# A change to a kernel

A Trainium2 kernel in raw Bass. Each change is traced through the code before it is run; then its result is given, and at the end why.

## The inputs

From the reference program:

~~~python
D_MODEL = 1024
BATCH = 1
SEQ = 512
DEPTH = 2
HEAD_DIM = 64
A_HEADS = 8
A_KV_HEADS = 2
B_GROUPS = ((128, 1), (512, 4), (2048, 16))
B_HEADS_PER_GROUP = 4
B_HEADS = len(B_GROUPS) * B_HEADS_PER_GROUP
GRID_W = 64
ROPE_THETA = 10000.0
Q_BLOCK = 128
N_EXPERTS = 16
N_GROUPS = 4
EXPERTS_PER_GROUP = N_EXPERTS // N_GROUPS
TOP_K = 2
D_EXPERT = 256
LN_EPS = 1e-5
RMS_EPS = 1e-6
DN_ALPHA = (2.0 * DEPTH) ** 0.25
DN_BETA = (8.0 * DEPTH) ** -0.25
A_Q = A_HEADS * HEAD_DIM
A_KV = A_KV_HEADS * HEAD_DIM
B_W = B_HEADS * HEAD_DIM
B_OUT = B_HEADS_PER_GROUP * HEAD_DIM
N_IN = A_Q + 2 * A_KV + 3 * B_W + 2 * D_MODEL
IN_SPLITS = (A_Q, A_Q + A_KV, A_Q + 2 * A_KV, A_Q + 2 * A_KV + B_W,
             A_Q + 2 * A_KV + 2 * B_W, A_Q + 2 * A_KV + 3 * B_W)
EPS = 1e-6
D_FF = 4 * D_MODEL
N_EVEN = (DEPTH + 1) // 2
N_ODD = DEPTH // 2
CHUNK = 128
BLOCK_Q = 128
REL_BUCKETS = 32
REL_MAX_DIST = 128
N_BIAS_HEADS = 8
SSD_D_INNER = D_MODEL
SSD_HEAD_DIM = 64
SSD_GROUPS = 4
def setup_inputs(seed=0):
    out = dict(first_inputs(seed))
    for name, value in second_inputs(seed + 1).items():
        if name != "x":
            out[name + "_2"] = value
    return out
def setup_inputs(seed=0):
    import zlib
    import numpy as np
    out = dict(_drawn_inputs(seed))
    spreads = {}
    factors = {'b_ada': 3.191,
     'q_norm_g': 8.0,
     'k_norm_g': 21.918,
     'router_bias': 2.669,
     'e_conv_b_2': 5.899,
     'e_D_2': 16.072,
     'o_sinks_2': 8.0}
    for name, (base, spread) in spreads.items():
        noise = np.random.default_rng([zlib.crc32(name.encode()), seed]).standard_normal(out[name].shape)
        drawn = base * np.exp(spread * noise) if base else spread * noise
        out[name] = jnp.asarray(drawn.astype(out[name].dtype))
    for name, factor in factors.items():
        out[name] = (out[name] * factor).astype(out[name].dtype)
    return out
~~~

## The kernel

This version passes the check below. Parts that the changes do not touch are left out, as marked.

~~~python
import itertools
import math
from contextlib import ExitStack, contextmanager
import numpy as np
import concourse.bass as bass
from concourse import mybir
F32 = mybir.dt.float32
F32R = mybir.dt.float32r
ALU = mybir.AluOpType
ACT = mybir.ActivationFunctionType
AX = mybir.AxisListType.X
P = 128
S = 512
NT = S // P
D = 1024
KD = D // P
# ... lines 17 to 23 left out
N_EXP, EPG, D_EXP = 16, 4, 256
SIDE = 128
BLOCKS = (2 * S + N_EXP * (P - 1)) // P
# ... lines 27 to 30 left out
HALF = 2048
# ... lines 32 to 34 left out
BIAS_W = 640
# ... lines 36 to 47 left out
def stage(nc, names):
    nc.reset_free_semaphores(sorted(nc.free_semaphores))
    with ExitStack() as c:
        sems = [c.enter_context(nc.semaphore(fresh(n))) for n in names.split()]
# ... lines 52 to 56 left out
def bcast(ap, axis, n):
    u = ap.unsqueeze(axis)
    return u.to_broadcast([n if i == axis else d for i, d in enumerate(u.shape)])
def chain(pe, out, lhs, rhs, ks, first=True, last=True):
    for i, k in enumerate(ks):
        mm = pe.matmul(out, lhs(k), rhs(k), start=first and i == 0, stop=last and i == len(ks) - 1)
# ... lines 63 to 70 left out
def warm_up(k, pe, bank, n=12):
    for _ in range(n):
        pe.matmul(k.ps[:, bank, 0:P], k.ident[:], k.ident[:], start=True, stop=True)
class Weights:
# ... lines 75 to 77 left out
        self.landed, (self.high, self.low, self.read) = sems[0:2], sems[2:5]
# ... lines 79 to 86 left out
    def split_high(self, act, u, i, dmas, words=HALF):
        act.wait_ge(self.landed[i], dmas)
        act.wait_ge(self.read, 2 * u + i + 1)
        self.k.nc.scalar.copy(self.k.parts[0][:, i, 0:words], self.k.ring[:, i, 0:words]).then_inc(self.high, 1)
    def start_low(self, pool):
        pool.nop().then_inc(self.low, 2)
    def split_low(self, pool, u, i, words=HALF):
        pool.wait_ge(self.high, 2 * u + i + 1)
        self.k.nc.gpsimd.tensor_tensor(self.k.parts[1][:, i, 0:words], self.k.ring[:, i, 0:words],
                                       self.k.parts[0][:, i, 0:words].bitcast(F32), ALU.subtract).then_inc(self.low, 1)
# ... lines 97 to 105 left out
    def low_ready(self, pe, u, i):
        pe.wait_ge(self.low, 2 * u + i + 3)
# ... lines 108 to 111 left out
    def part(self, a, i, kt, n):
        return self.k.parts[a][:, i, 0:kt * n].rearrange("p (k n) -> p k n", k=kt)
def pair_of(nc, c, name, shape, side=None):
    return tuple(c.enter_context(nc.sbuf_tensor(fresh(name + e), shape, F32R, side=side)) for e in ("_hi", "_lo"))
def constants():
# ... lines 117 to 151 left out
    hot = np.zeros((33, BIAS_W), f)
# ... lines 153 to 170 left out
class Core:
    def __init__(self, nc, c, A, K):
        self.nc, self.A, self.K = nc, A, K
        sb = lambda n, s: c.enter_context(nc.sbuf_tensor(fresh(n), s, F32))
        self.x = sb("x_res", [P, NT, D])
        self.ring = sb("ring", [P, 2, HALF])
        self.parts = tuple(c.enter_context(nc.sbuf_tensor(n, [P, 2, HALF], F32R)) for n in ("w_hi", "w_lo"))
        self.ident = sb("ident_sb", [P, P])
        self.mod = sb("mod", [P, 48])
        self.cond = sb("cond", [P, 2, KD])
        self.ps = c.enter_context(nc.psum_tensor("ps", [P, 8, 512], F32))
# ... lines 182 to 191 left out
        self.scratch = nc.dram_tensor("scratch", [4 * S * D], F32, kind="Internal").ap()
# ... lines 193 to 204 left out
    for part, others in ((0, (0, 1)), (1, (0,))):
# ... lines 206 to 213 left out
def feature_unit(k, pe, W, hT, u, b, before=None):
# ... lines 215 to 228 left out
def start_up(k, x_source, w, b):
    nc, A = k.nc, k.A
    with ExitStack() as c:
        craw = c.enter_context(nc.sbuf_tensor(fresh("craw"), [P, 2, KD], F32))
        slots = c.enter_context(nc.sbuf_tensor(fresh("first_slots"), [P, 4, KD, 512], F32))
        acc = c.enter_context(nc.sbuf_tensor(fresh("first_acc"), [P, 4, 512], F32))
        H = 8
        hot, rel = c.enter_context(nc.sbuf_tensor(fresh("hot"), [33, BIAS_W], F32)), c.enter_context(nc.sbuf_tensor(fresh("rel"), [33, H], F32))
# ... lines 237 to 298 left out
class SideColumns:
    NAMES = "cols0_landed cols1_landed cols_sum cols_step"
    COUNT = 12
    def __init__(self, k, c, sems, which, width):
        self.k, self.which, self.width = k, which, width
        self.landed, (self.sum, self.step) = sems[0:2], sems[2:4]
        self.slots = c.enter_context(k.nc.sbuf_tensor(fresh("cols_slots"), [P, 2, KD, width], F32))
        self.acc = c.enter_context(k.nc.sbuf_tensor(fresh("cols_acc"), [P, self.COUNT * width], F32))
# ... lines 307 to 311 left out
    def work(self, dve, s, i, round_, at):
        V, slot, acc, cond = self.k.nc.vector, self.slots[:, i], self.acc[:, bass.ds(at, self.width)], self.k.cond[:, self.which, :]
# ... lines 314 to 319 left out
class Handover:
    NAMES = ("row_landed rows_made row_out tile_done y_out half_sq y_sum y_root x_added x_sq x_root in_made turned high_out low_out "
             "gate_out hand_step")
    def __init__(self, k, c, sems, y, out, xn, junk, sums=None, gains=None, rows=None, whole=False, late_rows=None):
        sb = lambda name, s: c.enter_context(k.nc.sbuf_tensor(fresh(name), s, F32))
        self.k, self.y, self.out, self.xn, self.junk, self.sums, self.gains, self.whole = k, y, out, xn, junk, sums, gains, whole
# ... lines 326 to 335 left out
        ps = self.k.ps
# ... lines 337 to 360 left out
        for r, bank in zip((4, 5), self.gate_banks()):
# ... lines 362 to 406 left out
    def high(self, act, t):
# ... lines 408 to 419 left out
        V, y, x = self.k.nc.vector, self.y[:, t, :], self.k.x[:, t, :]
# ... lines 421 to 424 left out
    def modulate(self, dve, t, link):
        V, xn = self.k.nc.vector, self.xn[:, t % 2, :]
# ... lines 427 to 447 left out
def by_tile(k, pe, W, u, hand, src, kt):
    half = kt // 2
    wv = [[W.part(a, i, half, 512) for a in range(2)] for i in range(2)]
    def part(t, i):
        for a, others in ((0, (0, 1)), (1, (0,))):
            (W.low_ready if a else W.high_ready)(pe, u, i)
            for q in range(half):
                for o in others:
                    mm = pe.matmul(k.ps[:, 4 + t, :], src[o][:, half * i + q, t * P:(t + 1) * P], wv[i][a][:, q, :],
                                   start=i == 0 and a == 0 and q == 0 and o == 0, stop=i == 1 and a == 1 and q == half - 1)
        return mm
# ... lines 459 to 556 left out
class Heads:
    NAMES = "start_done gated sq_made ms_made rooted y_made turned high_out low_out head_step"
    def __init__(self, k, c, sems, src, out, nh, before=None, after=None, column=None, row=None, squares=None):
        sb = lambda name, s: c.enter_context(k.nc.sbuf_tensor(fresh(name), s, F32))
        self.k, self.src, self.out, self.nh, self.before, self.after, self.column, self.row = k, src, out, nh, before, after, column, row
# ... lines 562 to 593 left out
        V, y, m = self.k.nc.vector, self.src[:, t, :], self.ms[:, t, :]
# ... lines 595 to 599 left out
        ins = V.tensor_tensor(self.per_head(y), self.per_head(y), bcast(m, 2, D // self.nh), ALU.mult)
# ... lines 601 to 613 left out
    def high(self, act, t):
# ... lines 615 to 621 left out
    def low(self, dve, t):
        dve.wait_ge(self.high_out, t + 1)
        V, cols = self.k.nc.vector, slice(t * P, (t + 1) * P)
        lo, hi = self.out[1][:, :, cols], self.out[0][:, :, cols].bitcast(F32)
# ... lines 626 to 629 left out
def norm_projection(k, w, y, first, heads, ahead, next_ahead, hand_of=None):
    nc = k.nc
    half = KD // 2
    with ExitStack() as c:
# ... lines 634 to 638 left out
        y_done, row_in = sems[15:17]
        hand, mod = hand_of(c, sems[17:]) if hand_of is not None else (None, None)
        row = None
        if hand is not None:
            y_done = hand.y_out
# ... lines 644 to 678 left out
        def _(pe):
            pe.nop().then_inc(W.read, 2)
            wv = [[W.part(a, i, half, 512) for a in range(2)] for i in range(2)]
            def part(t, i):
                pe.wait_ge(H.high_out, t + 1)
                W.high_ready(pe, 0, i)
                for a, o in ((0, 0), (0, 1), (1, 0)):
                    if o:
                        pe.wait_ge(H.low_out, t + 1)
                    if a:
                        W.low_ready(pe, 0, i)
                    for q in range(half):
                        mm = pe.matmul(k.ps[:, t, :], out[o][:, half * i + q, t * P:(t + 1) * P], wv[i][a][:, q, :],
                                       start=i == 0 and a == 0 and o == 0 and q == 0, stop=i == 1 and a == 1 and q == half - 1)
                return mm
# ... lines 694 to 805 left out
class SidePieces:
# ... lines 807 to 809 left out
    def __init__(self, k, c, sems, which, src, dst, slots=4):
# ... lines 811 to 813 left out
        self.slots = c.enter_context(k.nc.sbuf_tensor(fresh("pieces"), [P, self.n, self.ROWS, self.WIDTH], F32))
        self.acc = c.enter_context(k.nc.sbuf_tensor(fresh("piece_sums"), [P, 2, self.WIDTH], F32))
# ... lines 816 to 824 left out
    def work(self, dve, j):
        V, (s, r) = self.k.nc.vector, divmod(j, self.EACH)
        slot, acc, cond = self.slots[:, j % self.n], self.acc[:, s % 2, :], self.k.cond[:, self.which(s), :]
# ... lines 828 to 849 left out
        sb = lambda n_, s: c.enter_context(k.nc.sbuf_tensor(fresh(n_), s, F32))
# ... lines 851 to 879 left out
        V, k, n, nr, bcol, out = self.k.nc.vector, self.k, self.n, self.nr, self.bcol, self.out
# ... lines 881 to 892 left out
        sb = lambda n, s, t=F32: c.enter_context(k.nc.sbuf_tensor(fresh(n), s, t))
        self.k = k
        self.wr, self.wp = sb("wr", [P, KD, N_EXP]), pair_of(k.nc, c, "wr", [P, KD, N_EXP])
        self.rb, self.before = sb("rb", [P, N_EXP]), sb("before_sb", [P, 4, 4])
# ... lines 897 to 908 left out
        V = self.k.nc.vector
# ... lines 910 to 917 left out
def norm_to_hT(k, out, rms, eps, scale, shift, affine=None, store=None, src=None, mod=None, router=None, ahead=None, reload=None):
# ... lines 919 to 922 left out
    with ExitStack() as c:
        sb = lambda n, s: c.enter_context(nc.sbuf_tensor(fresh(n), s, F32))
        xn = k.ring[:].rearrange("p b n -> p (b n)").rearrange("p (t d) -> p t d", t=NT)
# ... lines 926 to 959 left out
        def _(dve):
# ... lines 961 to 1014 left out
            for q in range(KD):
                dve.wait_ge(high_out, q + 1)
                hi, lo = out[0][:, q, :].bitcast(F32), out[1][:, q, :]
# ... lines 1018 to 1105 left out
    U = len(plan)
# ... lines 1107 to 1109 left out
        sb = lambda n, s: c.enter_context(nc.sbuf_tensor(fresh(n), s, F32))
# ... lines 1111 to 1271 left out
def order_v0(k, v0c, v0):
    n = BG * (HD + 1)
    back = k.scratch[0:S * n]
# ... lines 1275 to 1291 left out
def attention(k, groups, loads=(), space=None, late=(), ahead=None, warm=12, round_at=None):
    nc = k.nc
    with ExitStack() as c:
        sb = lambda n, s: c.enter_context(nc.sbuf_tensor(fresh(n), s, F32))
        pr, sc, pT = space[0][:, 0:3], space[1][:, 0:3], (space[0][:, 3], space[1][:, 3])
        bank = (0, 1, 6, 7)
# ... lines 1298 to 1366 left out
        def _(act):
# ... lines 1368 to 1391 left out
            for i in range(N + 1):
# ... lines 1393 to 1398 left out
                if v >= 0 and by_act[v]:
# ... lines 1400 to 1402 left out
                    nc.scalar.copy(pT[v % 2], k.ps[:, 2 + v % 2, :]).then_inc(t_act, 1)
# ... lines 1404 to 1462 left out
def branches(k, w_in, wa, wb, wo, hT, T, tail_of, sums, b, g1, g2, ahead, w_side):
# ... lines 1464 to 1468 left out
    with ExitStack() as c:
        sb = lambda n, s: c.enter_context(nc.sbuf_tensor(fresh(n), s, F32))
# ... lines 1471 to 1476 left out
        (block, *sems, gate_out, moved, rows_landed, rows_done, rows_out, f_in, f_done, ob_done, t_done, o_high, o_low,
# ... lines 1478 to 1484 left out
        U = [T["U0"][:], T["U12"][:, :, 0], T["U12"][:, :, 1]]
# ... lines 1486 to 1525 left out
        def _(act):
            def split(u, i):
                W.split_high(act, u, i, 16 * (u + 1) if u < 4 else 64 + 32 * (u - 3), 1536 if u >= 4 else HALF)
            def transposed_high(q):
                act.wait_ge(t_done, q + 1)
                nc.scalar.copy(oT[0][:, q, :], k.ps[:, q % 4, :]).then_inc(o_high, 1)
            act.nop().then_inc(W.high, 1)
# ... lines 1533 to 1548 left out
            for h in range(4):
                for m in (2 * h, 2 * h + 1):
                    act.wait_ge(pair_sum, m + 1)
                    nc.scalar.copy(mT[0][:, m, :], tmp[:, 0, m % 2, :]).then_inc(m_high, 1)
# ... lines 1553 to 1558 left out
        def _(pe):
# ... lines 1560 to 1569 left out
            def heads_a(i):
# ... lines 1571 to 1573 left out
                for q in range(4):
                    for t in range(NT):
                        mm = pe.transpose(k.ps[:, q, t * P:(t + 1) * P], T["oa"][:, t, q * P:(q + 1) * P], k.ident[:])
                    mm.then_inc(t_done, 1)
# ... lines 1578 to 1586 left out
            for q in range(2):
# ... lines 1588 to 1590 left out
                mm.then_inc(t_done, 1)
# ... lines 1592 to 1608 left out
        def _(dve):
# ... lines 1610 to 1651 left out
            def low_of(q):
                dve.wait_ge(o_high, q + 1)
                V.tensor_tensor(oT[1][:, q, :], k.ps[:, q % 4, :], oT[0][:, q, :].bitcast(F32), ALU.subtract).then_inc(o_low, 1)
# ... lines 1655 to 1661 left out
            def merge_low(m):
                dve.wait_ge(m_high, m + 1)
                V.tensor_tensor(mT[1][:, m, :], tmp[:, 0, m % 2, :], mT[0][:, m, :].bitcast(F32), ALU.subtract).then_inc(merged, 1)
# ... lines 1665 to 1680 left out
def out_projection(k, hT, wo, g1, affine, scale, shift, router, early, ahead):
    nc = k.nc
    with ExitStack() as c:
        sb = lambda n, s: c.enter_context(nc.sbuf_tensor(fresh(n), s, F32))
        more = pair_of(nc, c, "w_out_more", [P, 2, HALF])
        gb, xn, exact, tmp = sb("gb", [P, 2, D]), sb("x_normed", [P, 2, D]), sb("modulated", [P, 2, D]), sb("tmp_o", [P, 2, 512])
# ... lines 1687 to 1695 left out
        part = lambda n, a, i: (k.parts, more)[n][a][:, i, :]
# ... lines 1697 to 1714 left out
        def _(pe):
            def product_of(t, n):
                o = k.ps[:, 2 * t + n, :]
                w = [[part(n, a, i).rearrange("p (k n) -> p k n", k=4) for i in range(2)] for a in range(2)]
                for i in range(2):
                    pe.wait_ge(high, 2 * n + i + 1)
# ... lines 1721 to 1754 left out
        def _(act):
            def split_high(n, i):
                if n:
                    act.wait_ge(landed[i], 16)
                else:
                    act.wait_ge(k.ahead[i], ahead)
                nc.scalar.copy(part(n, 0, i), raw(n, i)).then_inc(high, 1)
# ... lines 1762 to 1770 left out
            def modulate(t):
# ... lines 1772 to 1780 left out
                nc.scalar.copy(hT[0][:, :, tile(t)], u).then_inc(high_out, 1)
            act.nop().then_inc(high, 1)
# ... lines 1783 to 1796 left out
        def _(dve):
            link = Link(dve, step)
            V = nc.vector
            def split_low(n, i):
                dve.wait_ge(high, 2 * n + i + 1)
                V.tensor_tensor(part(n, 1, i), raw(n, i), part(n, 0, i).bitcast(F32), ALU.subtract).then_inc(low, 1)
# ... lines 1803 to 1830 left out
            def low_part(t):
                if t in by_scalar:
                    dve.wait_ge(high_out, by_scalar.index(t) + 1)
                V.tensor_tensor(hT[1][:, :, tile(t)], in_blocks(t), hT[0][:, :, tile(t)].bitcast(F32), ALU.subtract).then_inc(low_out, 1)
# ... lines 1835 to 1873 left out
class BlockUnits:
# ... lines 1875 to 1880 left out
        self.place = {u: s for s, u in enumerate(self.order)}
    def read(self, kind, b):
        return self.place[kind, b] + 1
    def slot(self, s):
        return s % RAW
    def turn(self, s):
        return (s - RAW) // RAW + 1
    def previous(self, s):
# ... lines 1889 to 1895 stand in the diff
        self.k, self.wg, self.wu = k, wg, wu
        self.raw_sep, self.yb, self.xb = sb("raw_sep", [P, 2, HALF]), sb("y_block", [P, 2, D]), sb("x_block", [P, 2, D])
        self.units = BlockUnits()
    def first(self, s):
        return self.raw_sep[:, s, :] if s < 2 else (self.xb, self.yb)[s - 2][:].rearrange("p b n -> p (b n)")
# ... lines 1901 to 1905 left out
def moe(k, l, hT, wg, wu, wd, grow, router, early):
    nc = k.nc
    G = N_EXP // EPG
    U = BlockUnits()
    with ExitStack() as c:
# ... lines 1911 to 1917 stand in the diff
        sel = sb("sel_r", [P, NT * G, EPG])
        gt, eq = sb("gt_r", [P, NT * G, EPG, EPG]), sb("eq_r", [P, NT * G, EPG, EPG])
        top = sb("top_r", [P, NT * G, EPG])
        grp, gm, den = sb("grp_r", [P, NT, G]), sb("gm_r", [P, NT, G]), sb("den_r", [P, NT])
        nb, start, shift = sb("nb_r", [P, N_EXP]), sb("start_r", [P, N_EXP]), sb("shift_r", [P, N_EXP])
        slot = sb("slot_r", [P, NT, N_EXP])
        pick, total = sb("pick_r", [P, 2, NT]), sb("total_r", [P, NT])
        rows = sb("rows_r", [P, 2, NT], mybir.dt.int32)
        of_f, of = sb("of_f", [P, BLOCKS - N_EXP]), sb("of_r", [P, BLOCKS - N_EXP], mybir.dt.int32)
# ... lines 1927 to 1933 stand in the diff
        raw = lambda s: early.first(s) if s < RAW else raw_sep[:, U.slot(s), :] if U.slot(s) < 2 else k.ring[:, U.slot(s) - 2, :]
        def part(a, s):
            q = s % PARTS
            if q < 2:
# ... lines 1938 to 1951 stand in the diff
        NB = BLOCKS
        def low_ready(eng, s):
            eng.wait_ge(low_dve, s + 1)
        @block.sync
        def _(sp):
            expert = {b: b for b in range(N_EXP)}
            def x_rows(b):
                if b >= DIRECT + 2:
                    sp.wait_ge(t_done, b - 1)
                sp.dma_start(xb[:, b % 2, :], k.slots_x[b * P:(b + 1) * P, :]).then_inc(x_landed[b % 2], 16)
            for s, (kind, b) in enumerate(U.order):
                if s < RAW:
                    continue
                if s == RAW + 2:
                    sp.wait_ge(scattered, 128 * l + 128)
                    low_ready(sp, 2)
                    x_rows(DIRECT)
                    x_rows(DIRECT + 1)
                    sp.wait_ge(of_done, 1)
                if U.previous(s) is not None:
                    low_ready(sp, U.previous(s))
                if kind == "A" and N_EXP <= b + 1 < NB:
                    n = b + 1 - N_EXP
                    expert[b + 1] = bass.ds(sp.value_load(of[0:1, n:n + 1], min_val=0, max_val=N_EXP - 1), 1)
                e, dst, done = expert[b] if b >= N_EXP else slice(b, b + 1), raw(s), raw_landed[U.slot(s)]
                if kind == "C":
# ... lines 1978 to 1985 left out
        def _(pool):
            pool.wait_ge(rows_done, 1)
            for t in range(NT):
                pool.wait_ge(x_rows_out, t + 1)
                for i in range(2):
                    nc.gpsimd.indirect_dma_start(k.slots_x, bass.IndirectOffsetOnAxis(rows[:, i, t:t + 1], 0), xn[:, t, :], None).then_inc(scattered, 16)
            low_ready(pool, len(U.order) - 1)
            for i in range(2):
                pool.wait_ge(y_stored[i], 16 * ((NB + 1 - i) // 2))
# ... lines 1995 to 1999 left out
        def _(pe):
# ... lines 2001 to 2008 left out
            def rows_back(t):
                if t >= 2:
                    pe.wait_ge(x_rows_out, t - 1)
                for q in range(KD):
# ... lines 2013 to 2015 left out
                    if q == KD - 1:
                        mm.then_inc(back, 1)
# ... lines 2018 to 2029 left out
                mm = pe.matmul(k.ps[:, 3, (r + 1) * N_EXP:NT * N_EXP], ones[:], bcast(m[:, r, :], 1, NT - 1 - r), start=False, stop=r == NT - 2)
            mm.then_inc(ranked, 1)
# ... lines 2032 to 2050 stand in the diff
            def gate_up(b, kind, first, last):
                s, o = U.place[kind, b], k.ps[:, b % 2, :]
                pe.wait_ge(high, s + 1)
                for q in range(4):
                    for a in range(2):
                        mm = pe.matmul(o, xT[b % 2][a][:, q + (4 if last else 0), :], gu(0, s, q), start=first and q == 0 and a == 0, stop=False)
                low_ready(pe, s)
# ... lines 2058 to 2103 stand in the diff
                if s < RAW:
                    act.wait_ge(k.first_units, 128 * l + 128)
                else:
                    act.wait_ge(raw_landed[U.slot(s)], 32 * U.turn(s))
                if s >= PARTS:
                    act.wait_ge(unit_read, s - PARTS + 1)
                nc.scalar.copy(part(0, s), raw(s)).then_inc(high, 1)
            def features_high(b):
# ... lines 2112 to 2118 stand in the diff
            nc.scalar.activation(sT[:], k.ps[0:N_EXP, 0, :], ACT.Sigmoid).then_inc(score, 1)
            split_high(0)
            row_tile(0)
            split_high(1)
            row_tile(1)
            split_high(2)
# ... lines 2125 to 2145 stand in the diff
                if b + 1 < NB and U.place["B", b + 1] >= RAW:
                    split_high(U.place["B", b + 1])
                if NB - NT - 2 <= b < NB - 2:
                    x = k.x[:, b - (NB - NT - 2), :]
# ... lines 2150 to 2159 stand in the diff
        def _(dve):
            link = Link(dve, step)
            V = nc.vector
            V.tensor_copy(ident_r[:], k.ident[:]).then_inc(ident_done, 1)
            V.tensor_scalar(ones[:], k.ident[:], 0.0, 1.0, ALU.mult, ALU.add).then_inc(ones_done, 1)
# ... lines 2165 to 2168 left out
            def split_low(s):
                dve.wait_ge(high, s + 1)
                if s >= PARTS:
                    dve.wait_ge(unit_read, s - PARTS + 1)
                V.tensor_tensor(part(1, s), raw(s), part(0, s).bitcast(F32), ALU.subtract).then_inc(low_dve, 1)
# ... lines 2174 to 2202 left out
            link(V.scalar_tensor_tensor(shift[:], start[:], float(P), to_overflow, ALU.mult, ALU.add))
            link(V.tensor_scalar(slot[:], rank, P + 0.5, None, ALU.is_gt))
            link(V.tensor_tensor(slot[:], slot[:], bcast(shift[:], 1, NT), ALU.mult))
            link(V.tensor_tensor(slot[:], slot[:], rank, ALU.add))
            link(V.tensor_tensor(slot[:], slot[:], bcast(first_row, 1, NT), ALU.add))
            link(V.tensor_tensor(slot[:], slot[:], mask, ALU.mult))
            link(V.tensor_reduce(pick[:, 1, :], slot[:], AX, ALU.max))
# ... lines 2210 to 2218 stand in the diff
            link(V.tensor_tensor(fit, bcast(nb[0:1], 1, NO), bcast(overflow[0:1], 2, N_EXP), ALU.is_le))
            link(V.tensor_reduce(of_f[0:1], fit, AX, ALU.add))
            link(V.tensor_scalar(of_f[0:1], of_f[0:1], N_EXP - 1.0, None, ALU.min))
            V.tensor_copy(of[0:1], of_f[0:1]).then_inc(of_done, 1)
            link(V.tensor_tensor(slot[:], slot[:], bcast(pick[:, 1, :], 2, N_EXP), ALU.is_equal))
            link(V.tensor_tensor(slot[:], slot[:], mask, ALU.mult))
            link(V.tensor_tensor(mask, mask, slot[:], ALU.subtract))
            link(V.tensor_tensor(slot[:], slot[:], sc[:], ALU.mult))
            link(V.tensor_tensor(mask, mask, sc[:], ALU.mult))
            link(V.tensor_reduce(wts[:, 1, :], slot[:], AX, ALU.add))
            link(V.tensor_reduce(wts[:, 0, :], mask, AX, ALU.add))
# ... lines 2230 to 2262 stand in the diff
                    split_low(U.place["C", b])
                    dve.wait_ge(sg_done, b + 1)
# ... lines 2265 to 2270 stand in the diff
                dve.wait_ge(got[t], 32 * l + 32)
                for i in range(2):
                    src = k.ring[:, t // 2, (t % 2) * D:(t % 2 + 1) * D] if i == 0 else raw_sep[:, t // 2, (t % 2) * D:(t % 2 + 1) * D]
                    link(V.scalar_tensor_tensor(k.x[:, t, :], src, wts[:, i, t:t + 1], k.x[:, t, :], ALU.mult, ALU.add))
def first_layer(k, l, last_store):
    nc, A = k.nc, k.A
# ... lines 2277 to 2280 left out
        sb = lambda n, s: c.enter_context(nc.sbuf_tensor(fresh(n), s, F32))
# ... lines 2282 to 2454 left out
def conv_projection(k, w, hT, xbc, z, T, side_of, ahead):
    nc, A = k.nc, k.A
    plan = [(3072, SSD_HEADS, "few")] + [(1024 + 512 * s, 512, "xbc") for s in range(4)] + [(512 * s, 512, "z") for s in range(2)]
    U = len(plan)
    until = (2, 4, 6, 8, 10, 11, 12)
    pieces = [range(a, b) for a, b in zip((0,) + until, until)]
    with ExitStack() as c:
        sb = lambda n, s: c.enter_context(nc.sbuf_tensor(fresh(n), s, F32))
# ... lines 2463 to 2467 left out
        (block, *sems, free_act, free_dve, in_landed, par_landed, small_t, dt_out, taps_out, first_tap, conv_done, silu_done, t_done, t_out,
# ... lines 2469 to 2504 left out
        def _(pe):
            def small_ones(i):
# ... lines 2507 to 2512 left out
                pe.transpose(k.ps[:, 2, 0:80], raw[:], k.ident[0:80, 0:80]).then_inc(small_t, 1)
# ... lines 2514 to 2524 left out
            def token_major(bank, q0):
                for q in range(q0, q0 + 4):
                    for t in range(NT):
                        mm = pe.transpose(k.ps[:, bank + q - q0, t * P:(t + 1) * P], xbc[:, q, 3 + t * P:3 + (t + 1) * P], k.ident[:])
                    mm.then_inc(t_done, 1)
# ... lines 2530 to 2564 left out
        def _(act):
# ... lines 2566 to 2572 left out
            def token_major(bank, q0):
                for q in range(q0, q0 + 4):
                    act.wait_ge(t_done, q + 1)
                    dst = T["xh"][:, :, q * P:(q + 1) * P] if q < 8 else T["Bt"][:, :, q - 8, :]
                    nc.scalar.copy(dst, k.ps[:, bank + q - q0, :].rearrange("p (t n) -> p t n", t=NT)).then_inc(t_out, 1)
# ... lines 2578 to 2591 left out
            for u in range(1, U + 1):
# ... lines 2593 to 2600 left out
                if u == 2:
                    act.wait_ge(small_t, 1)
                    nc.scalar.copy(dt[:], k.ps[:, 1, 0:NT * SSD_HEADS].rearrange("p (t h) -> p t h", t=NT)).then_inc(dt_out, 1)
# ... lines 2604 to 2634 left out
        def _(dve):
# ... lines 2636 to 2659 left out
            def sums_to_factors():
# ... lines 2661 to 2666 left out
                V.tensor_tensor(dte[:], etot[:], cs[:], ALU.subtract).then_inc(sums_out, 1)
# ... lines 2668 to 2699 left out
def mlp(k, w1, w2, hT, y, ahead, side_of=None, mod=None, next_ahead=None, store=None):
    nc = k.nc
    with ExitStack() as c:
# ... lines 2703 to 2707 left out
        C = 4
        sb = lambda name, s: c.enter_context(nc.sbuf_tensor(fresh(name), s, F32))
        side = SideColumns(k, c, sems[22:], 1, 256) if side_of is not None else None
        xn, junk = sb("x_normed", [P, 2, D]), sb("squares", [P, 2, 512])
        gains = side.slots[:].rearrange("p a b n -> p (a b n)")[:, 0:2 * D].rearrange("p (a d) -> p a d", a=2) if side is not None else None
        hand = Handover(k, c, sems[5:22], y, hT if side is not None else None, xn, junk, side.acc[:] if side is not None else None, gains)
        @block.sync
        def _(sp):
# ... lines 2716 to 2731 left out
            if side is not None:
                sp.wait_ge(W.low, 8 * C + 2)
# ... lines 2734 to 2740 left out
        def _(act):
            act.nop().then_inc(W.high, 2)
# ... lines 2743 to 2837 left out
        sb = lambda n, s: c.enter_context(nc.sbuf_tensor(fresh(n), s, F32))
# ... lines 2839 to 2845 left out
        (block, front, seg_done, dec_done, m_done, back, y_out, x_made, xd_done, aged, st_done, skip_done, step) = c.enter_context(stage(
            nc, "front seg_done dec_done m_done back y_out x_made xd_done aged st_done skip_done step"))
# ... lines 2848 to 2977 left out
        sb = lambda n, s: c.enter_context(nc.sbuf_tensor(fresh(n), s, F32))
# ... lines 2979 to 3086 left out
    nc, A = k.nc, k.A
# ... lines 3088 to 3106 left out
        sb = lambda n, s: c.enter_context(nc.sbuf_tensor(fresh(n), s, F32))
# ... lines 3108 to 3126 left out
def retention(k, T, y, next_ahead, ahead):
    nc = k.nc
    H = RET_HEADS
    with ExitStack() as c:
        sb = lambda n, s: c.enter_context(nc.sbuf_tensor(fresh(n), s, F32))
# ... lines 3132 to 3134 left out
        block, in_landed, front, s_done, back, y_out, st_done, step = c.enter_context(
# ... lines 3136 to 3194 left out
    nc, A = k.nc, k.A
# ... lines 3196 to 3198 left out
    U = len(plan)
# ... lines 3200 to 3202 left out
        sb = lambda n, s: c.enter_context(nc.sbuf_tensor(fresh(n), s, F32))
# ... lines 3204 to 3362 left out
    nc, A = k.nc, k.A
# ... lines 3364 to 3366 left out
        sb = lambda n, s: m.enter_context(nc.sbuf_tensor(fresh(n), s, F32))
# ... lines 3368 to 3408 left out
    nc, A = k.nc, k.A
    mid = k.scratch[2 * S * D:3 * S * D]
    with ExitStack() as c:
        sb = lambda n, s: c.enter_context(nc.sbuf_tensor(fresh(n), s, F32))
# ... lines 3413 to 3471 left out
~~~

## The check

Each version is built for the chip and then run in the instruction-level simulator with its race detector on. The run must end, and the outputs must be finite and agree with the reference within bounds. A version can fail by a data race, a semaphore race, a deadlock, NaN or inf, wrong values, a read of memory that it has not written, or a refusal by the build. The simulator fills memory that was never written with NaN and refuses most reads of bytes that still belong to an earlier tile.

## Change 1, to the kernel above

~~~diff
--- before.py
+++ after.py
@@ -1889,7 +1889,7 @@
         return None if s in (6, 7) else s - RAW
     def halves(self, s):
         return self.order[s][1], slice(0, 4) if self.order[s][0] == "A" else slice(4, 8)
-RAW, PARTS, DIRECT = 4, 6, 2
+RAW, PARTS, DIRECT = 4, 6, 1
 class ExpertBuffers:
     def __init__(self, k, c, wg, wu):
         sb = lambda n, s: c.enter_context(k.nc.sbuf_tensor(fresh(n), s, F32))
@@ -1911,7 +1911,7 @@
         sb = lambda n, s, t=F32: c.enter_context(nc.sbuf_tensor(fresh(n), s, t))
         rb, before, first_of, tri = router.rb, router.before, router.first_of, router.tri
         more_rows, overflow, first_row, to_overflow, place = (router.steps[:, a:b] for a, b in ((0, 3), (3, 10), (10, 26), (26, 42), (42, 42 + P)))
-        hot = sb("hot_r", [P, DIRECT, NT, P])
+        hot = sb("hot_r", [P, NT, P])
         ones, tri_r, ident_r = (sb(n, [P, P], F32R) for n in ("ones_r", "tri_r", "ident_r"))
         chosen = sb("chosen_r", [P, NT * N_EXP], F32R)
         sc, sT = sb("sc_r", [P, NT, N_EXP]), sb("sT_r", [N_EXP, S])
@@ -1927,7 +1927,8 @@
         wts = sb("wts_r", [P, 2, NT])
         xb, yb, raw_sep = early.xb, early.yb, early.raw_sep
         xT = [pair_of(nc, c, "xT", [P, KD, P]) for _ in range(2)]
-        sg, act_t = sb("sg", [P, 2, D_EXP]), sb("act_t", [P, 2, D_EXP])
+        sg_act = sb("sg_act", [P, 4, D_EXP])
+        sg, act_t, picked = sg_act[:, 0:2, :], sg_act[:, 2:4, :], sg_act[:].rearrange("p b n -> p (b n)")
         aT = [pair_of(nc, c, "aT", [P, 2, P]) for _ in range(2)]
         more = pair_of(nc, c, "w_more", [P, 2, HALF])
         xn = k.ring[:].rearrange("p b n -> p (b n)").rearrange("p (t d) -> p t d", t=NT)
@@ -1938,14 +1939,13 @@
                 return k.parts[a][:, q, :]
             return more[a][:, q - 2, :] if q < 4 else hT[a][:, 4 * (q - 4):4 * (q - 3), :].rearrange("p k n -> p (k n)")
         features = lambda ap: ap[:].rearrange("p (b q) n -> p b (q n)", b=2)
-        x_bank = lambda b: 5 if b == 1 else 2
         back_banks = lambda t: k.ps[:, 5:7, :] if t % 2 == 0 else k.ps[:, 0:2, :]
         gu = lambda a, s, kk: part(a, s).rearrange("p (g k n) -> p g k n", g=2, k=4)[:, :, kk, :]
         (block, ones_done, ident_done, score, score_t, mask_done, ranked, rows_done, of_done,
-         raw0, raw1, raw2, raw3, x0_landed, x1_landed, high, low_dve, unit_read, t_done, xh_done, xs_done, back, x_rows_out, hot_done, x_scaled,
+         raw0, raw1, raw2, raw3, x0_landed, x1_landed, high, low_dve, unit_read, t_done, xh_done, xs_done, back, x_rows_out, hot_done, pick_done, picked_out, x_scaled,
          sg_done, act_done, at_done, ah_done, al_done, y_done, y0_stored, y1_stored, step) = c.enter_context(
             stage(nc, "ones_done ident_done score score_t mask_done ranked rows_done of_done "
-                      "raw0 raw1 raw2 raw3 x0_landed x1_landed high low_dve unit_read t_done xh_done xs_done back x_rows_out hot_done x_scaled "
+                      "raw0 raw1 raw2 raw3 x0_landed x1_landed high low_dve unit_read t_done xh_done xs_done back x_rows_out hot_done pick_done picked_out x_scaled "
                       "sg_done act_done at_done ah_done al_done y_done y0_stored y1_stored step"))
         raw_landed, x_landed, y_stored = (raw0, raw1, raw2, raw3), (x0_landed, x1_landed), (y0_stored, y1_stored)
         scattered, *got = k.row_moves
@@ -2032,19 +2032,20 @@
             rows_back(2)
             rows_back(3)
             keep_busy(6)
-            def pick_features(b):
-                if b == 0:
-                    pe.wait_ge(hot_done, 1)
-                    pe.wait_ge(x_rows_out, NT)
-                for q in range(KD):
-                    o = k.ps[:, x_bank(b) + q // 4, (q % 4) * P:(q % 4 + 1) * P]
+            def pick_rows():
+                pe.wait_ge(hot_done, 1)
+                for n in range(2):
                     for t in range(NT):
-                        mm = pe.matmul(o, xn[:, t, :].rearrange("p (f k) -> p k f", k=KD)[:, q, :], hot[:, b, t, :], start=t == 0, stop=t == NT - 1)
-                mm.then_inc(t_done, 1)
+                        pe.wait_ge(x_rows_out, t + 1)
+                        mm = pe.matmul(k.ps[:, 5 + n, :], hot[:, t, :], xn[:, t, n * 512:(n + 1) * 512], start=t == 0, stop=t == NT - 1)
+                mm.then_inc(pick_done, 1)
             def to_features(b):
-                pe.wait_ge(x_landed[b % 2], 16 * ((b - DIRECT) // 2) + 16)
-                pe.wait_ge(xs_done, b)
-                v = xb[:, b % 2, :].rearrange("p (f k) -> p k f", k=KD)
+                if b < DIRECT:
+                    pe.wait_ge(picked_out, 1)
+                else:
+                    pe.wait_ge(x_landed[b % 2], 16 * ((b - DIRECT) // 2) + 16)
+                    pe.wait_ge(xs_done, b)
+                v = (picked if b < DIRECT else xb[:, b % 2, :]).rearrange("p (f k) -> p k f", k=KD)
                 for q in range(KD):
                     mm = pe.transpose(k.ps[:, 2 + q // 4, (q % 4) * P:(q % 4 + 1) * P], v[:, q, :], k.ident[:])
                 mm.then_inc(t_done, 1)
@@ -2058,46 +2059,57 @@
                 for q in range(4):
                     mm = pe.matmul(o, xT[b % 2][0][:, q + (4 if last else 0), :], gu(1, s, q), start=False, stop=last and q == 3)
                 return mm
-            for b in range(DIRECT):
-                pick_features(b)
-            for b in range(NB + 1):
-                v = b - 1
-                if DIRECT <= b < NB - 1:
+            def act_back(v):
+                pe.wait_ge(act_done, v + 1)
+                if v >= 1:
+                    pe.wait_ge(al_done, v)
+                av = act_t[:, v % 2, :].rearrange("p (n f) -> p f n", f=2)
+                for f in range(2):
+                    mm = pe.transpose(k.ps[:, 4, (2 * (v % 2) + f) * P:(2 * (v % 2) + f + 1) * P], av[:, f, :], k.ident[:])
+                mm.then_inc(at_done, 1)
+            def down(v):
+                s = U.place["C", v]
+                pe.wait_ge(ah_done, v + 1)
+                pe.wait_ge(al_done, v + 1)
+                pe.wait_ge(high, s + 1)
+                if v >= 1:
+                    pe.wait_ge(y_done, v)
+                w = [part(a, s).rearrange("p (f n) -> p f n", f=2) for a in range(2)]
+                for n in range(2):
+                    for f in range(2):
+                        for a in range(2):
+                            pe.matmul(k.ps[:, 5 + n, :], aT[v % 2][a][:, f, :], w[0][:, f, n * 512:(n + 1) * 512], start=f == 0 and a == 0, stop=False)
+                low_ready(pe, s)
+                for n in range(2):
+                    for f in range(2):
+                        mm = pe.matmul(k.ps[:, 5 + n, :], aT[v % 2][0][:, f, :], w[1][:, f, n * 512:(n + 1) * 512], start=False, stop=f == 1)
+                mm.then_inc(unit_read, 1)
+            def first_half(b):
+                pe.wait_ge(xs_done, b + 1)
+                if b >= 2:
+                    pe.wait_ge(act_done, b - 1)
+                gate_up(b, "A", True, False).then_inc(unit_read, 1)
+            def second_half(b):
+                gate_up(b, "B", False, True).then_inc(unit_read, 1)
+            pick_rows()
+            to_features(0)
+            first_half(0)
+            second_half(0)
+            act_back(0)
+            to_features(1)
+            first_half(1)
+            second_half(1)
+            to_features(2)
+            down(0)
+            for b in range(2, NB + 1):
+                if b < NB - 1:
                     to_features(b + 1)
                 if b < NB:
-                    pe.wait_ge(xs_done, b + 1)
-                    if b >= 2:
-                        pe.wait_ge(act_done, b - 1)
-                    gate_up(b, "A", True, False).then_inc(unit_read, 1)
-                if v >= 0:
-                    pe.wait_ge(act_done, v + 1)
-                    if v >= 1:
-                        pe.wait_ge(al_done, v)
-                    av = act_t[:, v % 2, :].rearrange("p (n f) -> p f n", f=2)
-                    for f in range(2):
-                        mm = pe.transpose(k.ps[:, 4, (2 * (v % 2) + f) * P:(2 * (v % 2) + f + 1) * P], av[:, f, :], k.ident[:])
-                    mm.then_inc(at_done, 1)
+                    first_half(b)
+                act_back(b - 1)
                 if b < NB:
-                    gate_up(b, "B", False, True).then_inc(unit_read, 1)
-                if b == DIRECT - 1:
-                    to_features(b + 1)
-                if v >= 0:
-                    s = U.place["C", v]
-                    pe.wait_ge(ah_done, v + 1)
-                    pe.wait_ge(al_done, v + 1)
-                    pe.wait_ge(high, s + 1)
-                    if v >= 1:
-                        pe.wait_ge(y_done, v)
-                    w = [part(a, s).rearrange("p (f n) -> p f n", f=2) for a in range(2)]
-                    for n in range(2):
-                        for f in range(2):
-                            for a in range(2):
-                                pe.matmul(k.ps[:, 5 + n, :], aT[v % 2][a][:, f, :], w[0][:, f, n * 512:(n + 1) * 512], start=f == 0 and a == 0, stop=False)
-                    low_ready(pe, s)
-                    for n in range(2):
-                        for f in range(2):
-                            mm = pe.matmul(k.ps[:, 5 + n, :], aT[v % 2][0][:, f, :], w[1][:, f, n * 512:(n + 1) * 512], start=False, stop=f == 1)
-                    mm.then_inc(unit_read, 1)
+                    second_half(b)
+                down(b - 1)
         @block.scalar
         def _(act):
             def split_high(s):
@@ -2112,7 +2124,7 @@
                 act.wait_ge(t_done, b + 1)
                 if b >= 2:
                     act.wait_ge(unit_read, U.read("B", b - 2))
-                nc.scalar.copy(features(xT[b % 2][0]), k.ps[:, x_bank(b):x_bank(b) + 2, :]).then_inc(xh_done, 1)
+                nc.scalar.copy(features(xT[b % 2][0]), k.ps[:, 2:4, :]).then_inc(xh_done, 1)
             def row_tile(t):
                 act.wait_ge(back, t + 1)
                 nc.scalar.copy(xn[:, t, :].rearrange("p (b n) -> p b n", b=2), back_banks(t)).then_inc(x_rows_out, 1)
@@ -2125,21 +2137,22 @@
             row_tile(2)
             split_high(3)
             row_tile(3)
-            for b in range(DIRECT):
-                features_high(b)
+            act.wait_ge(pick_done, 1)
+            nc.scalar.copy(picked.rearrange("p (b n) -> p b n", b=2), k.ps[:, 5:7, :]).then_inc(picked_out, 1)
+            features_high(0)
             for b in range(NB + 1):
                 v = b - 1
-                if DIRECT <= b < NB - 1:
+                if 2 <= b < NB - 1:
                     features_high(b + 1)
-                if b + 1 < NB and U.place["A", b + 1] >= RAW:
+                if 2 <= b and b + 1 < NB:
                     split_high(U.place["A", b + 1])
                 if v >= 0:
                     act.wait_ge(at_done, v + 1)
                     if v >= 2:
                         act.wait_ge(unit_read, U.read("C", v - 2))
                     nc.scalar.copy(aT[v % 2][0][:].rearrange("p f n -> p (f n)"), k.ps[:, 4, 256 * (v % 2):256 * (v % 2 + 1)]).then_inc(ah_done, 1)
-                if b == DIRECT - 1:
-                    features_high(b + 1)
+                if b == 1:
+                    features_high(1)
                 if b >= 2:
                     act.wait_ge(y_done, b - 1)
                     act.dma_start(k.slots_y[(b - 2) * P:(b - 1) * P, :], yb[:, b % 2, :]).then_inc(y_stored[b % 2], 16)
@@ -2150,10 +2163,14 @@
                     nc.scalar.activation(x, x, ACT.Identity, scale=ALPHA).then_inc(x_scaled, 1)
                 if b < NB:
                     split_high(U.place["C", b])
+                    if b == 0:
+                        split_high(U.place["A", 2])
                     act.wait_ge(unit_read, U.read("B", b))
                     if b >= 2:
                         act.wait_ge(act_done, b - 1)
                     nc.scalar.activation(sg[:, b % 2, :], k.ps[:, b % 2, 0:D_EXP], ACT.Silu).then_inc(sg_done, 1)
+                if b == 1:
+                    features_high(2)
             act.wait_ge(y_done, NB)
             act.dma_start(k.slots_y[(NB - 1) * P:NB * P, :], yb[:, (NB - 1) % 2, :]).then_inc(y_stored[(NB - 1) % 2], 16)
         @block.vector
@@ -2210,9 +2227,7 @@
             link(V.tensor_reduce(total[:], slot[:], AX, ALU.add))
             link(V.tensor_tensor(pick[:, 0, :], total[:], pick[:, 1, :], ALU.subtract))
             V.tensor_scalar(rows[:], pick[:], -1.0, None, ALU.add).then_inc(rows_done, 1)
-            for b in range(DIRECT):
-                ins = V.scalar_tensor_tensor(hot[:, b], bcast(slot[:, :, b], 2, P), -float(P * b), bcast(place, 1, NT), ALU.add, ALU.is_equal)
-            ins.then_inc(hot_done, 1)
+            V.tensor_tensor(hot[:], bcast(slot[:, :, 0], 2, P), bcast(place, 1, NT), ALU.is_equal).then_inc(hot_done, 1)
             NO = NB - N_EXP
             link(V.tensor_tensor(nb[:], nb[:], start[:], ALU.add))
             fit = eq[0:1].rearrange("p a b c -> p (a b c)")[:, 0:NO * N_EXP].rearrange("p (b e) -> p b e", e=N_EXP)
@@ -2230,33 +2245,32 @@
             def split_x(b):
                 dve.wait_ge(xh_done, b + 1)
                 hi, lo = xT[b % 2]
-                V.tensor_tensor(features(lo), k.ps[:, x_bank(b):x_bank(b) + 2, :], features(hi).bitcast(F32), ALU.subtract).then_inc(xs_done, 1)
+                V.tensor_tensor(features(lo), k.ps[:, 2:4, :], features(hi).bitcast(F32), ALU.subtract).then_inc(xs_done, 1)
             def scaled_rows(v):
                 dve.wait_ge(unit_read, U.read("C", v))
                 if v >= 2:
                     dve.wait_ge(y_stored[v % 2], 16 * (v // 2))
                 V.tensor_tensor(yb[:, v % 2, :].rearrange("p (b n) -> p b n", b=2), k.ps[:, 5:7, :], grow[:].rearrange("p (b n) -> p b n", b=2),
                                 ALU.mult).then_inc(y_done, 1)
-            split_low(0)
-            split_low(1)
-            for b in range(DIRECT):
-                split_x(b)
-            split_low(2)
+            for s in range(3):
+                split_low(s)
+            split_x(0)
             split_low(3)
             for b in range(NB + 1):
                 v = b - 1
                 if b >= 2:
                     scaled_rows(b - 2)
-                if DIRECT <= b < NB - 1:
+                if 2 <= b < NB - 1:
                     split_x(b + 1)
-                if b + 1 < NB and U.place["A", b + 1] >= RAW:
+                if 2 <= b and b + 1 < NB:
                     split_low(U.place["A", b + 1])
                 if v >= 0:
                     dve.wait_ge(ah_done, v + 1)
                     hi, lo = (aT[v % 2][a][:].rearrange("p f n -> p (f n)") for a in range(2))
                     V.tensor_tensor(lo, k.ps[:, 4, 256 * (v % 2):256 * (v % 2 + 1)], hi.bitcast(F32), ALU.subtract).then_inc(al_done, 1)
-                if b == DIRECT - 1:
-                    split_x(b + 1)
+                if b == 1:
+                    split_x(1)
+                    split_low(U.place["A", 2])
                 if b + 1 < NB and U.place["B", b + 1] >= RAW:
                     split_low(U.place["B", b + 1])
                 if b < NB:
@@ -2265,6 +2279,8 @@
                     if b >= 2:
                         dve.wait_ge(at_done, b - 1)
                     V.tensor_tensor(act_t[:, b % 2, :], k.ps[:, b % 2, D_EXP:2 * D_EXP], sg[:, b % 2, :], ALU.mult).then_inc(act_done, 1)
+                if b == 1:
+                    split_x(2)
             scaled_rows(NB - 1)
             dve.wait_ge(x_scaled, NT)
             for t in range(NT):
~~~

### Trace

1. The diff, hunk by hunk.
   - `DIRECT` goes from 2 to 1. It is used by `x_rows`, the preload at `s == RAW + 2` and the `x_landed` thresholds.
   - `hot` shrinks from [P, 2, NT, P] to [P, NT, P].
   - `sg` and `act_t` become halves of one `sg_act` [P, 4, 256]. `picked` is a view over all of it.
   - `x_bank` goes. Semaphores `pick_done` and `picked_out` are added.
   - PE: `pick_features` (old banks 2, 3 and 5, 6) becomes `pick_rows` into banks 5, 6, with `to_features(0)` from `picked`. The first trips are unrolled into `first_half`, `second_half`, `act_back` and `down`.
   - ACT: `features_high` always reads banks 2:4. There is a new copy into `picked`, the A2 split moves to b == 0, and `features_high(1)` and `(2)` sit in trip 1.
   - DVE: one `hot` compare, and `split_x` reads banks 2:4. The start is now `split_low(0..2)`, `split_x(0)`, `split_low(3)`, with `split_x(1)` and `(2)` in trip 1.

2. Space. `hot` loses 2048 bytes per partition. `sg_act` is 4096 bytes, equal to the old `sg` plus `act_t`. SBUF use falls. Two more semaphores leave the stage list far below the 256 on the core, of which some are reserved.

3. Unit order. The ACT splits before the loop are 0..3. Trip 0 gives C0 then A2, trip 1 gives B2, C1, and trip 2 gives A3, B3, C2. The old sequence after 0..3 was C0, A2, B2, C1, A3, B3, C2, so `high` counts the same units. DVE gives 0, 1, 2, 3, C0, A2, B2, C1: the same order for `low_dve`. On PE `unit_read` rises A0=1, B0=2, A1=3, B1=4, C0=5, A2=6, B2=7, C1=8, as before. At the last trips, `2 <= b and b + 1 < NB` still gives A(NB-1), and `down(NB-1)` falls in trip b = NB. These close.

4. Row loads. `x_rows(1)` goes to `xb[:, 1]` and raises `x_landed[1]` to 16. `x_rows(2)` goes to `xb[:, 0]` and raises `x_landed[0]` to 16. `to_features(1)` waits 16*0+16 and `to_features(2)` waits 16*(1//2)+16 = 16. `to_features(3)` waits 32. `x_rows(3)` waits `t_done` >= 2, which is `to_features(1)`, the last reader of `xb[:, 1]`. The counts fit. The calls to `x_rows` for b >= 3 are left out, so whether they follow `DIRECT` cannot be settled.

5. Does the unrolled start deadlock? PE `first_half(1)` needs `xs_done` 2, which is `split_x(1)` on DVE in trip 1, after `ah_done` 1. ACT reaches that after `at_done` 1, from `act_back(0)`, which PE issues earlier. `split_x(2)` needs `xh_done` 3, hence `t_done` 3, from `to_features(2)` after `second_half(1)`; that needs only `high` 4 and `low_dve` 4. `down(0)` then needs `high` 5 and `low_dve` 5, given in trip 0. B2 and C1 splits need `unit_read` 1 and 2, and their loads need the scatters. No cycle appears in the printed lines.

6. The `picked` alias. Its writer waits `pick_done`; its reader `to_features(0)` waits `picked_out`. The first later write is `sg[:, 0]` by ACT after `unit_read` 2, which PE raises after those transposes. The skill's TensorE page has matmuls complete in program order. `act_t[:, 0]` follows `sg_done`. Closed. The later write of banks 5, 6 by `down(0)` is behind `picked_out`, waited in `to_features(0)`. Closed too.

7. Banks 5, 6 at the start of `pick_rows`. `back_banks(2)` is `k.ps[:, 5:7, :]`. PE fills it in `rows_back(2)`; ACT empties it in `row_tile(2)`, the third increment of `x_rows_out`. Does PE hold the third increment before it overwrites bank 5? `rows_back(3)` waits `x_rows_out` >= t - 1 = 2. `pick_rows` then waits `hot_done` >= 1 and, for n = 0, t = 0, `pe.wait_ge(x_rows_out, t + 1)`, that is 1. Its first matmul has `start=True` on `k.ps[:, 5 + n, :]`, bank 5. The third increment is awaited only at t = 2, after two matmuls have written bank 5. The old code held `pe.wait_ge(x_rows_out, NT)` before its first write.

8. Could `hot_done` supply it? DVE raises it after the routing chain and `rows_done`. The printed chain takes no input from ACT's row copies. ACT runs `split_high(2)` and then `row_tile(2)`, and the routing chain printed has no wait on either. Some DVE lines before it are left out, but none is shown to wait for `x_rows_out`. `keep_busy(6)` is PE work with its body out of sight. So PE's write of bank 5 and ACT's read of banks 5, 6 are unordered by anything printed. The Trainium skill's page on PSUM says two engines on one bank and quadrant at once raise a collision, reads included.

9. Ring reuse. `xn` is `k.ring`: tiles 0, 1 in ring half 0 and tiles 2, 3 in half 1. Unit 6 has slot 2, so `raw(6)` is `k.ring[:, 0, :]`, and unit 7 is half 1. `previous` returns None for both, so only the block at `s == RAW + 2` guards them: `scattered`, `low_ready(sp, 2)`, `of_done`.

10. What ended the PE reads of `xn` before? The old DVE ran `split_low(0)`, `split_low(1)`, `split_x(0)`, `split_x(1)`, `split_low(2)`. `low_dve` >= 3 therefore implied `xh_done` 2, hence `t_done` 2, hence both picks finished. Now `split_low(2)` precedes `split_x(0)`. It waits only for `high` 3, which ACT raises before `row_tile(2)`. `low_dve` >= 3 says nothing about `pick_rows`.

11. Do the other guards cover it? `scattered` needs `rows_done` and `x_rows_out` 4 and proves the DMA reads of `xn` done, not PE's. `of_done` follows `hot_done` on DVE, which PE awaits before reading; it is no proof that PE has read. `x_rows(1)` and `x_rows(2)` are below `DIRECT + 2` = 3, so neither waits `t_done`. Thus the weight load into `k.ring[:, 0, :]` is unordered with the matmuls reading `xn[:, 0..1, :]`, and unit 7 likewise with `xn[:, 2..3, :]`. The eight scatters probably take longer than the matmuls, so values may stay right, but no semaphore fixes that. The lines issuing the load are partly left out.

12. The `xb` and `yb` storage. Unit 2 lies in `xb`, and `low_ready(sp, 2)` still covers its last read. Unit 3 lies in `yb`, first rewritten by `scaled_rows(0)` after `split_low(3)` and `unit_read` 5. These hold.

13. Weighing. The arithmetic of direct block 0 is sound: slot numbers compared with `place` at offset 0, rows picked and then transposed. Two orderings are lost: bank 5 overwritten behind a wait for one row tile where three are needed, and ring halves reloaded with no wait on `pick_rows`. The bank 5 conflict is met first, the ring one a little later. Both missing orders hold on every schedule, while changed values would depend on timing. The forecast is a report from the race detector.

Verdict before the run: it fails with a data race (chance of passing: 6 in 100).

### Result

The version failed with a data race.

~~~text
PsumBankConflict: PSUM bank conflict (core 0): PE WRITE(ps) and the earlier Activation READ(ps) both use PSUM bank 5, partitions 0-31, and nothing orders them: the earlier instruction is Activation instruction #259 and engine PE is only synchronized with Activation instructions through #257.
Prior Instruction I-6834 : ACT TensorCopy wait:S[back_259]>=3 out=[dt.float32@ring_1_set+2048:[[4096, 128], [1, 1024]]] in=[dt.float32@ps_set+2560:[[4096, 128], [1, 1024]]]  update:S[x_rows_out_260]++1
Current Instruction I-5407 :  PE Matmult wait:S[x_rows_out_260]>=1 out=[dt.float32@ps_set+2560:[[4096, 128], [1, 512]]] in=[dt.float32@ring_1_set:[[4096, 128], [1, 512]], dt.float32@hot_r_204_set:[[512, 128], [1, 128]]] start_tensor_calc=True stop_tensor_calc=False tile_size=(128, 128) tile_position=(0, 0) 
~~~

## Trying a fix

Step 7 found it: Activation #259, waiting back >= 3, is `row_tile(2)` reading from ps offset 2560, bank 5; PE holds only x_rows_out >= 1 and reaches #257. The write needs count 3. Steps 10 and 11's unguarded ring reload needs `pick_done` on SP too.

~~~diff
--- before.py
+++ after.py
@@ -1965,4 +1965,5 @@
                 if s == RAW + 2:
                     sp.wait_ge(scattered, 128 * l + 128)
+                    sp.wait_ge(pick_done, 1)
                     low_ready(sp, 2)
                     x_rows(DIRECT)
@@ -2037,5 +2038,5 @@
                 for n in range(2):
                     for t in range(NT):
-                        pe.wait_ge(x_rows_out, t + 1)
+                        pe.wait_ge(x_rows_out, max(t + 1, 3))
                         mm = pe.matmul(k.ps[:, 5 + n, :], hot[:, t, :], xn[:, t, n * 512:(n + 1) * 512], start=t == 0, stop=t == NT - 1)
                 mm.then_inc(pick_done, 1)
~~~

Count 3 puts the read of banks 5 and 6 before PE's first write; the wait for 4 still precedes tile 3. `pick_done` follows every matmul that reads `xn`, so both ring loads come after them. It needs only routing, row copies and earlier PE work, none behind those loads, so no cycle appears. No space is added. The left-out `x_rows` calls and routing banks remain the main risk. Chance of passing: 84 in 100.

The patched version passed the check.

The pass confirms that the patched version runs clean in the simulator; it was not run on a chip. The try's words that PE holds only `x_rows_out` >= 1 describe the wait on the reported matmul: `rows_back(3)` had already waited for 2, the count that `row_tile(1)` raises, which fits the message's #257. The changed wait in `pick_rows` cures the reported fault and gives up the overlap of the first two tiles' matmuls with `row_tile(2)`. No run tested the `sp.wait_ge(pick_done, 1)` line alone. Standing before `x_rows(DIRECT)`, it also holds back two row loads that do not write the ring. The change otherwise stays whole.

## Why change 1 failed

The rule is in the message and on the Trainium skill's PSUM page: two engines on one bank and quadrant must be ordered. Before the change, the wait for all `NT` row copies ahead of any pick gave that order.

The fault can show on a chip. If the accesses overlap, the skill gives `PSUM_COLLISION` and wrong read data, and an early `start=True` matmul overwrites rows not yet copied. Whether timing makes them meet was not run.

The trace in hindsight. The forecast was right. Step 7 decided it, and step 8 closed the one alternative, `hot_done`. The result settles that neither the left-out DVE lines nor `keep_busy(6)` orders the pair. The second fault, in steps 9 to 11, is the ring reload not ordered after `pick_rows`. The patched version does not have it, since SP now waits `pick_done`; that race was not run alone, and it rested partly on left-out load lines. The left-out `x_rows` calls doubted in step 4 are the same in the patched version, which ran clean.

To carry over. When a matmul group is moved into PSUM banks that an earlier phase still drains, compare the first write's wait with the count raised by the last reader of those banks, not with the input tile's index. When a consumer of a reused buffer moves in the order, recheck which later wait implied that its reads had ended.
